# A change to a kernel

A Trainium2 kernel in Tile. Each change is traced through the code before it is run; then its result is given, and at the end why.

## The inputs

From the reference program:

~~~python
D_MODEL = 1024
BATCH = 1
SEQ = 2048
DEPTH = 1
DEC_BATCH = 1
DEC_SEQ = 2048
PAST_LEN = 128
HEAD_DIM = 64
A_HEADS = 8
A_KV_HEADS = 2
A_GROUP = A_HEADS // A_KV_HEADS
B_HEADS = 8
A_WIDTH = A_HEADS * HEAD_DIM
A_KV_WIDTH = A_KV_HEADS * HEAD_DIM
B_WIDTH = B_HEADS * HEAD_DIM
MIX_WIDTH = A_WIDTH + B_WIDTH
WINDOW = 128
A_BLOCK = 128
ROT_DIM = HEAD_DIM // 4
ROPE_THETA = 500000.0
GRID_W = 64
NA_ROWS_MAX = 8
NA_COLS = 16
NA_COL_BLOCK = 16
NA_KEY_COLS = 32
NA_N_COL_BLOCKS = GRID_W // NA_COL_BLOCK
PLE_DIM = 256
EPS = 1e-6
IN_WIDTHS = (A_WIDTH, A_KV_WIDTH, A_KV_WIDTH, A_WIDTH, B_WIDTH, B_WIDTH, B_WIDTH, B_WIDTH)
IN_WIDTH = sum(IN_WIDTHS)
IN_SPLITS = [int(v) for v in np.cumsum(IN_WIDTHS)[:-1]]
kernel_name = 'hymba_style_window_gqa_neighbourhood_encoder'
_drawn_inputs = setup_inputs
def setup_inputs(seed: int = 0) -> dict:
    key = jax.random.key(seed)
    ks = jax.random.split(key, 16)
    f32 = jnp.float32
    nrm = jax.random.normal
    return {
        'x_prompt': nrm(ks[0], (BATCH, SEQ, D_MODEL), f32),
        'x_sample': nrm(ks[1], (DEC_BATCH, DEC_SEQ, D_MODEL), f32),
        'p_prompt': nrm(ks[2], (DEPTH, BATCH, SEQ, PLE_DIM), f32),
        'p_sample': nrm(ks[3], (DEPTH, DEC_BATCH, DEC_SEQ, PLE_DIM), f32),
        'norm_w': 1.0 + 0.02 * nrm(ks[4], (DEPTH, D_MODEL), f32),
        'w_in': nrm(ks[5], (DEPTH, D_MODEL, IN_WIDTH), f32) * D_MODEL ** -0.5,
        'q_norm_a': 1.0 + 0.02 * nrm(ks[6], (DEPTH, HEAD_DIM), f32),
        'k_norm_a': 1.0 + 0.02 * nrm(ks[7], (DEPTH, HEAD_DIM), f32),
        'sink_a': 0.5 * nrm(ks[8], (DEPTH, A_HEADS), f32),
        'q_norm_b': 1.0 + 0.02 * nrm(ks[9], (DEPTH, HEAD_DIM), f32),
        'k_norm_b': 1.0 + 0.02 * nrm(ks[10], (DEPTH, HEAD_DIM), f32),
        'rpb_b': 0.1 * nrm(ks[11], (DEPTH, B_HEADS, 2 * NA_ROWS_MAX - 1, 2 * NA_COLS - 1), f32),
        'w_out': nrm(ks[12], (DEPTH, MIX_WIDTH, D_MODEL), f32) * MIX_WIDTH ** -0.5,
        'w_ple': nrm(ks[13], (DEPTH, PLE_DIM, D_MODEL), f32) * PLE_DIM ** -0.5,
        'w_ple_gate': nrm(ks[14], (DEPTH, D_MODEL, D_MODEL), f32) * D_MODEL ** -0.5,
    }
def setup_inputs(seed=0):
    import zlib
    import numpy as np
    out = dict(_drawn_inputs(seed))
    spreads = {}
    factors = {'norm_w': 8.0,
     'q_norm_a': 8.0,
     'k_norm_a': 8.0,
     'sink_a': 8.0,
     'q_norm_b': 8.0,
     'k_norm_b': 8.0,
     'rpb_b': 8.0,
     'p_prompt': 3.543,
     'p_sample': 3.551,
     'w_ple': 3.537,
     'w_ple_gate': 5.069}
    for name, (base, spread) in spreads.items():
        noise = np.random.default_rng([zlib.crc32(name.encode()), seed]).standard_normal(out[name].shape)
        drawn = base * np.exp(spread * noise) if base else spread * noise
        out[name] = jnp.asarray(drawn.astype(out[name].dtype))
    for name, factor in factors.items():
        out[name] = (out[name] * factor).astype(out[name].dtype)
    return out
~~~

## The kernel

This version passes the check below. Parts that the changes do not touch are left out, as marked.

~~~python
from contextlib import ExitStack
from functools import partial
from itertools import chain, islice
import numpy as np
import concourse.bass as bass
import concourse.tile as tile
from concourse import mybir
from concourse.masks import make_identity
F32 = mybir.dt.float32
F32R = mybir.dt.float32r
AF = mybir.ActivationFunctionType
ALU = mybir.AluOpType
# ... lines 13 to 15 left out
NT = SEQ // 128
KT = DM // 128
HD = 64
NEG = -1.0e30
EPS = 1e-6
ROW_WIN = {0: (0, 12), 1: (4, 15), 2: (12, 15), 3: (20, 12)}
COL_WIN = {0: (0, 24), 1: (8, 32), 2: (24, 32), 3: (40, 24)}
def window(b, cb):
    c0, nc_ = COL_WIN[cb]
    r0, nr = ROW_WIN[b]
    rows = 5 if nr == 15 and nc_ == 24 else 4
    return r0, nr, c0, nc_, rows
def chunks(nr, rows):
    first = list(range(0, nr - rows, rows)) + [nr - rows]
    return [(k, min(rows, z - k)) for k, z in zip(first, first[1:] + [nr])]
def row_type(b):
    return (0, 1, 1, 2)[b]
def col_type(cb):
    return (0, 1, 1, 2)[cb]
def query_rows(b, cb, j):
    r0, nr, _, _, rows = window(b, cb)
    k, n = chunks(nr, rows)[j]
    see = [r for r in range(8) if r0 + k - 7 <= min(max(8 * b + r - 4, 0), 24) <= r0 + k + n - 1]
    return (see[0], max(see[-1] + 1, 4)) if see[0] == 0 else (min(see[0], 4), see[-1] + 1)
def bias_offsets():
    off, pos = {}, 0
    for b in (0, 1, 3):
        for cb in (0, 1, 3):
            _, nr, _, nc_, _ = window(b, cb)
            off[(row_type(b), col_type(cb))] = (pos, nr * nc_)
            pos += 4 * nr * nc_
    return off, pos
BIAS_OFF, BIAS_COLS = bias_offsets()
PSB = {"pj": 3, "sc": 3, "ms": 2}
PSM = {"pt": "sc"}
# ... lines 51 to 63 left out
HOLD = {"wa": 20, "wb": 12, "wp": 0}
TW = 512
NU = SEQ // TW
AHEAD = 5
CP = 2
KB = 23
PLAN_A = (
    (0.04, 1, "sc", 0), (0.08, 1, "sc", 1), (0.11, 1, "sc", 2), (0.12, 1, "rest", 0), (0.14, 1, "sc", 3),
    (0.14, 1, "rest", 1), (0.21, 0, "pt", 0), (0.26, 0, "pt", 1), (0.30, 1, "qcopy", 0), (0.31, 0, "pt", 2),
    (0.32, 1, "exp", 0), (0.33, 1, "turn", 0), (0.33, 1, "turn", 1),
# ... lines 74 to 85 stand in the diff
    (0.00, 1, "sc", 0), (0.01, 0, "po", 0), (0.03, 1, "sc", 1), (0.05, 0, "po", 1), (0.07, 1, "sc", 2), (0.09, 0, "po", 2),
    (0.11, 1, "sc", 3), (0.16, 0, "po", 3), (0.16, 1, "exp", 0), (0.24, 0, "fin", 0), (0.35, 1, "prep", 0),
    (0.64, 1, "pt", 0), (0.73, 1, "pt", 1), (0.82, 1, "pt", 2), (0.91, 1, "pt", 3),
)
# ... lines 90 to 101 stand in the diff
    cp = ctx.enter_context(tc.tile_pool(name="const", bufs=1))
    pp = ctx.enter_context(tc.tile_pool(name="psum", bufs=2, space=bass.MemoryType.PSUM))
    def ptile(shape, tag, name):
        tag = PSM.get(tag, tag)
        return pp.tile(shape, F32, tag=tag, name=name, bufs=PSB[tag])
    main = ctx.enter_context(tc.tile_pool(name="main", bufs=1))
    space = main.tile([128, SB * 512], F32, tag="s", name="s")
    taken = [0]
    def s_tile():
        k = taken[0] % SB
# ... lines 112 to 136 left out
    def copied(src, rows, width):
        n = src.shape[1]
        d = dram.tile([rows, n], F32, tag=src.tensor.name + "_c", name=src.tensor.name + "_c")
        copies.extend((d[128 * j:128 * j + 128, c:c + width], src[128 * j:128 * j + 128, c:c + width])
                      for c in range(0, n, width) for j in range(rows // 128))
        return d
    def split_w(w, raw, sc, pin=lambda ins: ins):
        if sc is not None:
            pin(nc.scalar.activation(w[:, 0], raw, AF.Copy, scale=sc))
            pin(nc.vector.scalar_tensor_tensor(out=w[:, 1], in0=raw, scalar=sc, in1=w[:, 0].bitcast(F32),
                                               op0=ALU.mult, op1=ALU.subtract))
        else:
            pin(nc.scalar.copy(w[:, 0], raw))
            pin(nc.vector.tensor_tensor(out=w[:, 1], in0=raw, in1=w[:, 0].bitcast(F32), op=ALU.subtract))
    jobs, hold, step = [], [0], [2]
    P = tc.keep_in_program_order
    def pump(n=1):
        for _, job in jobs[:n]:
            job()
        del jobs[:n]
    def flush(key):
        pump(max((i + 1 for i, (k, _) in enumerate(jobs) if k == key), default=0))
# ... lines 159 to 162 left out
    def w_block(half, tag, j):
        if half == "p":
            return io["w_ple"][128 * j:128 * j + 128, 512 * tag:512 * tag + 512]
        if half == "o":
            h, c = int(tag[2]) - 1, int(tag[1]) - 1
            return io["w_out"][512 * h + 128 * j:512 * h + 128 * j + 128, 512 * c:512 * c + 512]
        c0 = 1280 + 1024 * half + (512 if tag == "wb" else 0)
        return io["w_in"][128 * j:128 * j + 128, c0:c0 + 512]
    def load_w(half, tag):
        ws = []
        hold[0], step[0] = HOLD[tag], 4
        for j in range(KT):
            w = main.tile([128, 2, 512], F32R, tag=f"{tag}{j}", name=f"{tag}{j}", bufs=1)
            nc.sync.dma_start(w.bitcast(F32), parts_d[half, tag, j])
            ws.append(w)
        return ws
    pre, due = [], []
    def presplit(load, parts=("high", "low")):
        if load:
            if due:
                key, t, slot = due.pop()
                nc.sync.dma_start(parts_d[key], t[:, 0:2].bitcast(F32))
            if to_split and (to_split[0][0] in (0, 1) or combined):
                if not pre:
                    pre.extend([ap.tile([128, 4, 512], F32R, tag="raw", name="pre", bufs=1), 0])
                pre[1] += 1
                due.append((to_split.pop(0), pre[0], 2 + pre[1] % 2))
                key, t, slot = due[0]
                (P if key[0] in ("p", "o") else lambda ins: ins)(nc.sync.dma_start(t[:, slot].bitcast(F32), w_block(*key)))
            else:
                pre.clear()
        elif due:
            key, t, slot = due[0]
            raw, sc = t[:, slot].bitcast(F32), nw[:, key[2]:key[2] + 1]
            if key[0] in ("p", "o"):
                behind(nc.scalar.copy(t[:, 0], raw))
                behind(nc.vector.tensor_tensor(out=t[:, 1], in0=raw, in1=t[:, 0].bitcast(F32), op=ALU.subtract))
            else:
                if "high" in parts:
                    behind(nc.scalar.activation(t[:, 0], raw, AF.Copy, scale=sc))
                if "low" in parts:
                    behind(nc.vector.scalar_tensor_tensor(out=t[:, 1], in0=raw, scalar=sc, in1=t[:, 0].bitcast(F32),
                                                          op0=ALU.mult, op1=ALU.subtract))
    def store_last():
        key, t, slot = due.pop()
        nc.sync.dma_start(parts_d[key], t[:, 0:2].bitcast(F32))
        pre.clear()
    def load_first(st, j, c, n):
        k = st.shape[1]
        nc.sync.dma_start(st[:, :, :n], io["w_in"][128 * j:128 * (j + k), c:c + n].rearrange("(j p) c -> p j c", p=128))
        return [st[:, i, :n] for i in range(k)]
    last_pe = []
    def pinned(ins):
        if last_pe:
            tc.add_manual_dep(ins.ins, last_pe.pop().name,
                              mybir.DependencyInfo(mybir.DependencyClass.NoSync, mybir.DependencyReason.DATA),
                              reason="tensor engine order")
        last_pe.append(ins.ins)
# ... lines 221 to 226 left out
    def tr(out, in_, eye=ident):
        if in_.dtype == F32R:
            pinned(nc.tensor.transpose(out.bitcast(F32R), in_, eye))
        else:
            pinned(nc.tensor.transpose(out, in_, eye.bitcast(F32)))
    def project(ps, xr, w, cost):
        for k in range(KT):
            for i, (a, b) in enumerate(((0, 0), (0, 1), (1, 0))):
                mm(ps, xr[:, a, k, :], w(k, b), k == 0 and i == 0, k == KT - 1 and i == 2)
                yield cost, k == KT - 1 and i == 2
    def softmax(i, ps, n, bias, sm, s=None):
        if s is None:
            s = s_tile()[:, :n]
        nc.vector.tensor_tensor_reduce(out=s, in0=ps[:, :n], in1=bias, scale=1.0, scalar=-3.0e38,
                                       op0=ALU.add, op1=ALU.max, accum_out=sm["mx"][:, i:i + 1])
        sm["s"].append(s)
    def sm_tiles():
        return {"s": [], **{k: ap.tile([128, 4], F32, tag=k, name=k, bufs=3) for k in ("mx", "nm", "den", "rd")}}
    last_ex, gates = [], [0]
    def after(ins, other):
        tc.add_manual_dep(ins.ins, other.name, mybir.DependencyInfo(mybir.DependencyClass.Sync, mybir.DependencyReason.DATA),
                          reason="behind the copies")
    def exps(sm, fct, gs, sink=None, turned=None):
        mx, nm, den, rd, ss = (sm[k] for k in ("mx", "nm", "den", "rd", "s"))
# ... lines 251 to 257 left out
        for n_, i in enumerate((0, 2, 1, 3) if sink is None else range(4)):
            ex = nc.scalar.activation(ss[i], ss[i], AF.Exp, bias=nm[:, i:i + 1], accum_out=den[:, i:i + 1])
            if sink is None:
                last_ex[:] = last_ex[-3:] + [ex.ins]
            if sink is None and (n_ == 0 or turned is not None):
                P(ex)
            if sink is None and turned is not None:
                waiting.append(i)
                for k in waiting[:1] if n_ in (1, 2) else waiting[:] if n_ == 3 else ():
                    to = turned[:, k, :ss[k].shape[-1]]
                    P(nc.scalar.dma_start(to.bitcast(F32), ss[k]))
                    ss[k] = to
# ... lines 270 to 275 left out
            behind(nc.vector.tensor_tensor(out=den, in0=den, in1=es, op=ALU.add))
            nc.vector.reciprocal(out=nm, in_=den)
            nc.gpsimd.tensor_copy(rd, nm)
            nc.gpsimd.tensor_copy(rd[0:64, 1::2], nm[64:128, 0::2])
            nc.gpsimd.tensor_copy(rd[64:128, 0::2], nm[0:64, 1::2])
        else:
            nc.vector.reciprocal(out=rd, in_=den)
        nc.gpsimd.tensor_scalar_mul(rd, rd, fct)
        gates[0] += sink is None
        g2 = ap.tile([128, 4, HD], F32, tag=("g2", "g2r")[gates[0] % 2], name="g2", bufs=1)
        nc.gpsimd.tensor_tensor(out=g2, in0=gs.rearrange("p (h d) -> p h d", h=4),
# ... lines 287 to 298 stand in the diff
        pin(nc.scalar.copy(q1[part][a:a + 64], pqt[a:a + 64]))
        yield True
        pin(nc.vector.tensor_tensor(out=q2[part][a:a + 64], in0=pqt[a:a + 64], in1=q1[part][a:a + 64].bitcast(F32),
                                    op=ALU.subtract))
        nc.gpsimd.tensor_copy(q1[part][z:z + 64], q1[part][a:a + 64])
        yield True
    ab_stack = ctx.enter_context(ExitStack())
    ap = ab_stack.enter_context(tc.tile_pool(name="ab", bufs=1))
    loads = []
    for f in range(2, 6 * NT):
        loads += [("x", f, 0), ("x", f, 1)]
        loads += [("n", f, 0), ("n", f, 1)] if f < 2 * NT else []
    loads, staged = iter(loads), {}
    def load_block(key, tag=None, bufs=None):
        kind, f, i = key
        staged[key] = main.tile([128, 512], F32, tag=tag, name="st" + kind, bufs=bufs) if tag else s_tile()
        if kind == "n":
            s, t = divmod(f, NT)
            src = io["x_n"][s][128 * t:128 * t + 128]
        else:
            src = io["x_a"][f] if f < 2 * NT else io["x_b"][f % (2 * NT)]
        nc.sync.dma_start(staged[key], src[:, 512 * i:512 * i + 512])
    def load_next():
        key = next(loads, None)
        if key is not None:
            load_block(key, "stage", 2)
    xt, stats = {}, {}
    def split(f, i, pin=lambda ins: ins, low=nc.gpsimd):
# ... lines 327 to 330 left out
        raw = staged.pop(("x", f, i)).rearrange("p (k t) -> p k t", k=4)
        hi, lo = (xt[f][:, a, 4 * i:4 * i + 4] for a in range(2))
        pin(nc.scalar.copy(hi, raw))
        low.tensor_tensor(out=lo, in0=raw, in1=hi.bitcast(F32), op=ALU.subtract)
        if f > 1:
            load_next()
    def square(f, i):
# ... lines 338 to 343 left out
        xn = staged.pop(("n", f, i))
# ... lines 345 to 348 left out
        if i == 1:
            for dst, src in copies[:CP] if f >= 2 else ():
                tc.keep_in_program_order(nc.sync.dma_start(dst, src))
                copies.pop(0)
# ... lines 353 to 362 left out
    st = [main.tile([128, 4, 256], F32, tag="p_t", name="ws", bufs=3) for _ in range(2)]
    raws_x, raws_q, raws_g = [], [], []
    for i in range(2):
        load_block(("x", 0, i), "stage", 2)
        raws_x += load_first(st[0][:, 2 * i:2 * i + 2], 2 * i, 0, 256)
    for i in range(2):
        raws_x += load_first(st[1][:, 2 * i:2 * i + 2], 4 + 2 * i, 0, 256)
# ... lines 370 to 372 left out
    raw = ap.tile([128, 4, 512], F32, tag="raw", name="ws", bufs=1)
    raws_q += load_first(raw[:, 0:2], 2, 256, 512)
    raws_q += load_first(raw[:, 2:4], 4, 256, 512)
# ... lines 376 to 394 left out
    blocks = [(half, tag, j) for half in range(2) for tag in ("wa", "wb") for j in range(KT)]
    parts_d = {(half, tag, j): dram.tile([128, 2, 512], F32, tag=f"sp_{half}{tag}{j}", name=f"sp_{half}{tag}{j}")
               for half, tag, j in blocks }
    for half, tag, j in [("p", m, j) for m in range(2) for j in range(2)] + \
            [("o", name, j) for name in ("a11", "a12", "a22") for j in range(4)]:
        parts_d[half, tag, j] = dram.tile([128, 2, 512], F32, tag=f"sp_{half}{tag}{j}", name=f"sp_{half}{tag}{j}")
# ... lines 401 to 406 left out
    for e in range(2):
        rows = slice(64 * e, 64 * e + 64)
        nc.vector.tensor_copy(snk[rows, 0].rearrange("p (a b) -> p a b", b=2),
                              snk_all[rows, e::2].unsqueeze(2).broadcast_to([64, 4, 2]))
    tab = [ap.tile([128, 2, NT, 16], F32, tag="vp", name=f"tab{i}", bufs=3) for i in range(2)]
    halves = []
    for j in range(KT):
        split_w(w_q[j], raws_q[j], nw[:, j:j + 1], halves.append if j == 3 else lambda ins: ins)
    P(nc.vector.tensor_tensor(out=wk[:, 0:1], in0=wkt[:, 0:1], in1=wkt[:, 1:2], op=ALU.mult))
    P(nc.vector.tensor_tensor(out=wk[:, 1:2], in0=wkt[:, 2:3], in1=wkt[:, 3:4], op=ALU.mult))
# ... lines 417 to 427 left out
    mask = ap.tile([128, 320], F32, tag="vp", name="mask", bufs=3)
# ... lines 429 to 433 left out
    q2s = []
# ... lines 435 to 439 left out
    ks_b, w_b, held = [], {}, {}
    v_d = {(half, s, cb): dram.tile([32, COL_WIN[cb][1], 4, 2, HD], F32, tag=f"v_d{half}{s}{cb}", name=f"v_d{half}{s}{cb}")
# ... lines 442 to 457 left out
    def proj_a(f):
# ... lines 459 to 467 left out
        P(nc.vector.tensor_scalar(out=ms, in0=ssq[:, 10:11], scalar1=ssq[:, 11:12], scalar2=1.0 / DM,
                                  op0=ALU.add, op1=ALU.mult))
        P(nc.vector.tensor_scalar(out=ee, in0=ms, scalar1=EPS, scalar2=EPS * EPS, op0=ALU.mult, op1=ALU.add))
# ... lines 471 to 480 left out
        def values():
            P(nc.scalar.activation(vv[:, t, :, 0, :], pv, AF.Copy, scale=y[:, 10:11]))
            P(nc.vector.scalar_tensor_tensor(out=vv[:, t, :, 1, :], in0=pv, scalar=y[:, 10:11],
                                             in1=vv[:, t, :, 0, :].bitcast(F32), op0=ALU.mult, op1=ALU.subtract))
        def rope(v, n, tb):
            r = ap.tile([128, 2, 8, 16], F32, tag="vr_", name="r", bufs=2)
# ... lines 487 to 492 left out
        kt = ap.tile([128, 4, HD], F32, tag="kt", name="kt", bufs=2)
        def roots():
            P(nc.vector.tensor_scalar(out=vr[:, 8:10], in0=ssq[:, 8:10], scalar1=1.0 / HD, scalar2=ee,
# ... lines 496 to 498 left out
        def keys():
            nc.gpsimd.tensor_scalar_mul(y[:, 11:12], y[:, 10:11], 0.5)
            behind(nc.vector.tensor_tensor(out=kt[:, 0:2, :], in0=pk[:, 0:128].rearrange("p (h d) -> p h d", d=HD),
                                           in1=y[:, 8:10].unsqueeze(2).broadcast_to([128, 2, HD]), op=ALU.mult))
# ... lines 503 to 505 left out
        for i, c in enumerate(project(pq, xr, lambda k, b: w_q[k][:, b, :], 215)):
# ... lines 507 to 512 left out
            if i == (PV if f not in last else PC + 5):
                values()
            if i == 5 and 2 < f < 2 * NT - 1:
                presplit(False, ("high",))
            if i == PD and late:
                late.pop()()
# ... lines 519 to 525 left out
        nc.vector.tensor_reduce(out=ssq[:, 0:8], in_=sq.rearrange("p (h d) -> p h d", d=HD), op=ALU.add, axis=AX.X)
        nc.vector.tensor_scalar(out=vr[:, 0:8], in0=ssq[:, 0:8], scalar1=1.0 / HD, scalar2=ee,
                                op0=ALU.mult, op1=ALU.add)
        rsqrt(vr[:, 0:8], y[:, 0:8], 8)
        q = ap.tile([128, 8, HD], F32, tag="qg", name="q", bufs=6)
        def queries():
            behind(nc.vector.tensor_tensor(out=q, in0=pq.rearrange("p (h d) -> p h d", d=HD),
                                           in1=y[:, 0:8].unsqueeze(2).broadcast_to([128, 8, HD]), op=ALU.mult))
            rope(q, 8, 0)
        yield 0, False
        pg = ptile([128, 512], "sc" if f == 1 else "pj", "pg")
        for i, c in enumerate(project(pg, xr, lambda k, b: w_g[k][:, b, :], 215)):
# ... lines 538 to 548 left out
            if i == 7 and t == NT - 1:
                ps = ptile([128, 512], "ms", "pms")
                tr(ps[:NT, :128], ms_a[:, NT * s:NT * s + NT])
# ... lines 552 to 561 left out
        if 1 < f < 2 * NT - 2:
            late.append(gate)
        else:
            gate()
        held[f] = q, gs, y
# ... lines 567 to 571 left out
    def combine():
        for i in range(2):
            for j in range(4):
                r = ap.tile([128, 2, 1024], F32, tag="raw", name="raw", bufs=1)
# ... lines 576 to 588 left out
    def regroup(s):
        rows = ms_d.rearrange("(r k c) -> r k c", k=4, c=16)
        regroups.extend((ms_b[:, i:i + 1], rows[8 * (i // 4):8 * (i // 4) + 8, i % 4, :].rearrange("r c -> c r"))
                        for i in range(NT * s, NT * s + NT))
    regroups = []
    def regroup_next():
        for dst, src in regroups[:2]:
            P(nc.sync.dma_start(dst, src))
# ... lines 597 to 605 left out
    def prep_a(f):
        q = turned_q.get(f, held[f][0])
        pqt = ptile([128, 512], "ms", "pqt")
        halves = pqt.rearrange("p (r x e q) -> p r e x q", r=2, x=2, e=2)
        for i in range(4):
            tr(halves[:, i // 2, i % 2], q[:, 2 * i:2 * i + 2, :].rearrange("p h d -> p (h d)"),
               ident.rearrange("p (x q) -> p x q", x=2))
        q1 = [ap.tile([128, 512], F32R, tag="q1", name="q1", bufs=3) for _ in range(2)]
        q2 = [q2s[f % 2][:, e] for e in range(2)]
        drain(split_q(pqt, q1, q2, 0))
        qrest[f] = split_q(pqt, q1, q2, 1)
        return q1, q2
    p_rot, s2, tn, tna, turned_q = [], [0], [], [], {}
    def turned_a():
        if not tna:
# ... lines 621 to 633 stand in the diff
        left, right = t > 0, t < NT - 1
        span = [(0 if left else 128 - 64 * half, 320 if right else 256 - 64 * half) for half in range(2)]
        sm, pairs, prs, got = sm_tiles(), [], [], {}
        def turn(pair):
            if left and right:
                to = turned_a()[:, 640 * pair:640 * pair + 640]
                nc.sync.dma_start(to.bitcast(F32), pairs[pair])
                pairs[pair] = to
        def sc(i):
            pair, half = divmod(i, 2)
            a, z = span[half]
            c0, n = 128 * t - 128 + 64 * half, z - a
            if half == 0:
                k = 640 * (s2[0] % 4)
                pairs.append(space[:, k:k + 640])
# ... lines 649 to 651 left out
            ps = ptile([128, 512], "sc", "sc")
            for j, q in enumerate(qs[f]):
                mm(ps[:, :n], q[kv][:, 128 * i:128 * i + 128], ks_a[:, kv, c0 + a:c0 + z], j == 0, j == 1)
            softmax(i, ps, n, mask[:, a:z], sm, pairs[pair][:, 320 * half + a:320 * half + z])
            if i == 3:
                got["ex"] = exps(sm, y[:, 11:12], gs[:, 256 * kv:256 * kv + 256],
                                 (snk[:, 0, 4 * kv:4 * kv + 4], snk[:, 1, 4 * kv:4 * kv + 4]))
                next(got["ex"])
        def pt(j):
            pt = ptile([128, 512], "pt", "pt")
            r, c = slice(0, 128), slice(0, 512)
            if j == 0:
                r, c = slice(0 if right else 64, 128 if left else 64), slice(0, 256)
                for pair in range(2):
                    tr(pt[:r.stop, 128 * pair:128 * pair + 128], pairs[pair][:, 256:256 + r.stop])
            else:
                if j == 1:
                    c = slice(0 if left else 256, 512 if right else 256)
                for x in range(c.start // 128, c.stop // 128):
                    half, pair = divmod(x, 2)
                    col = ((0, 512), (128, 384))[j - 1][half]
                    tr(pt[:, 128 * x:128 * x + 128], pairs[pair][:, col:col + 128])
            if not p_rot:
                p_rot.extend(main.tile([128, 2, 512], F32R, tag="p_t", name="pr", bufs=3) for _ in range(3))
# ... lines 676 to 678 left out
            parts = [(r, c, c)] if j else \
                [(slice(64 * x, 64 * x + 64), c, slice(256 * x, 256 * x + 256)) for x, there in enumerate((right, left)) if there]
            for r, c, to in parts:
                nc.scalar.copy(pr[r, 0, to], pt[r, c])
            for r, c, to in parts:
                nc.vector.tensor_tensor(out=pr[r, 1, to], in0=pt[r, c], in1=pr[r, 0, to].bitcast(F32), op=ALU.subtract)
            prs.append(pr)
        def po(j):
            if j == 0:
                got["po"] = ptile([128, 512], "ms", "po")
# ... lines 689 to 691 left out
            for d, c in steps:
                v = vv[:, t + d, kv].rearrange("p a d -> p (a d)")
                for i in range(2):
                    mm(got["po"][:, c], v, prs[j][:, i, c], j == 0 and i == 0 and d == steps[0][0], j == 2 and i == 1)
        def fin(_):
            pgt = ptile([128, 2, 128], "sc", "pgt")
            for i in range(2):
                tr(pgt[:, i, :], sm["g2"][:, 128 * i:128 * i + 128])
            ot = ap.tile([128, 2, 128], F32, tag="ot", name="ot", bufs=2)
            ph2 = got["po"].rearrange("p (x i e q) -> p e x i q", x=2, i=2, e=2)
            oh = ot.rearrange("p i (x q) -> p x i q", x=2)
            for e in range(2):
                a, z = 64 * e, 64 - 64 * e
                nc.scalar.copy(oh[a:a + 64], ph2[z:z + 64, e])
            for e in range(2):
                a = 64 * e
                nc.vector.tensor_tensor(out=oh[a:a + 64], in0=ph2[a:a + 64, e], in1=oh[a:a + 64], op=ALU.add)
# ... lines 709 to 715 stand in the diff
    def keys_b(kt, b, cb):
        pkt = ptile([128, 2, 16, 8], "ms", "pktb")
        for i in range(2):
            tr(pkt[:, i].rearrange("p c r -> p (c r)"), kt[:, 2 * i:2 * i + 2, :].rearrange("p h d -> p (h d)"))
        for e in range(2):
            a, z = 64 * e, 64 - 64 * e
            hi, lo = (ks_b[e][p:p + 64, 8 * b:8 * b + 8, :, 16 * cb:16 * cb + 16].rearrange("p r i c -> p i c r")
                      for p in (a, z))
            nc.scalar.copy(hi, pkt[a:a + 64])
            nc.vector.tensor_tensor(out=lo, in0=pkt[a:a + 64], in1=hi.bitcast(F32), op=ALU.subtract)
    def proj_b(f):
        half, st = divmod(f - 2 * NT, 2 * NT)
        s, j = divmod(st, NT)
        b, cb = divmod(j, 4)
        if f < 2 * NT + 8:
            regroup_next()
        if not ks_b:
            ks_b.extend(big([128, 32, 2, 64], F32R, f"ks_b{e}") for e in range(2))
        w_qk, w_vg = w_b[half]
        xr = xt.pop(f)
        pk = ptile([128, 512], "pj", "pqk")
        for i, c in enumerate(project(pk, xr, lambda k, b: ready("wa", k, w_qk)[:, b, :], 215)):
# ... lines 738 to 748 left out
        nc.vector.tensor_reduce(out=ssq, in_=sq.rearrange("p (h d) -> p h d", d=HD), op=ALU.add, axis=AX.X)
        vr = ap.tile([128, 8], F32, tag="vr", name="vrb", bufs=2)
        y = ap.tile([128, 8], F32, tag="y", name="yb", bufs=4)
        nc.vector.tensor_scalar(out=vr, in0=ssq, scalar1=1.0 / HD, scalar2=ep_b[:, st:st + 1],
                                op0=ALU.mult, op1=ALU.add)
        rsqrt(vr, y, 8)
        qg = ap.tile([128, 2, 4, HD], F32, tag="qg", name="qg", bufs=6)
        kt = ap.tile([128, 4, HD], F32, tag="kt", name="kb", bufs=2)
        def normed():
            for dst, c in ((kt, 4), (qg[:, 0], 0)):
                behind(nc.vector.tensor_tensor(out=dst, in0=pk[:, 64 * c:64 * c + 256].rearrange("p (h d) -> p h d", d=HD),
                                               in1=y[:, c:c + 4].unsqueeze(2).broadcast_to([128, 4, HD]), op=ALU.mult))
        yield 0, False
        pv = ptile([128, 512], "pj", "pvg")
        for i, c in enumerate(project(pv, xr, lambda k, b: ready("wb", k, w_vg)[:, b, :], 215)):
# ... lines 764 to 770 left out
            if i == (KB if f not in last else 10):
                if f < 2 * NT + 2:
                    pending.append((kt, b, cb))
                else:
                    keys_b(kt, b, cb)
        v = ap.tile([128, 4, 2, HD], F32R, tag="sq", name="vb", bufs=2)
        vp = pv[:, 0:256].rearrange("p (h d) -> p h d", d=HD)
        nc.scalar.activation(v[:, :, 0, :], vp, AF.Copy, scale=rs_b[:, st:st + 1])
        nc.vector.scalar_tensor_tensor(out=v[:, :, 1, :], in0=vp, scalar=rs_b[:, st:st + 1],
                                       in1=v[:, :, 0, :].bitcast(F32), op0=ALU.mult, op1=ALU.subtract)
        for w, (c0, ncol) in COL_WIN.items():
            lo, hi = max(c0, 16 * cb), min(c0 + ncol, 16 * cb + 16)
            if lo < hi:
                nc.sync.dma_start(v_d[half, s, w][8 * b:8 * b + 8, lo - c0:hi - c0].rearrange("r c h a d -> c r (h a d)"),
                                  v[8 * (lo - 16 * cb):8 * (hi - 16 * cb)].bitcast(F32).rearrange("p h a d -> p (h a d)"))
        gs = qg[:, 1].rearrange("p h d -> p (h d)")
        nc.scalar.activation(gs, pv[:, 256:512], AF.Tanh, scale=hr_b[:, st:st + 1])
        nc.vector.scalar_tensor_tensor(out=gs, in0=gs, scalar=1.0, in1=pv[:, 256:512], op0=ALU.add, op1=ALU.mult)
        held[f] = qg[:, 0], gs
        for _ in range(0 if f < 2 * NT + 7 else 2 if f % 3 == 0 else 1):
            if next(combining, 0) == 0:
# ... lines 792 to 801 stand in the diff
            a, z = 64 * e, 64 - 64 * e
            nc.scalar.activation(q1[e][a:a + 64], pqt[a:a + 64], AF.Copy, scale=wk[a:a + 64, 1:2])
            nc.vector.scalar_tensor_tensor(out=q2[e][a:a + 64], in0=pqt[a:a + 64], scalar=wk[a:a + 64, 1:2],
                                           in1=q1[e][a:a + 64].bitcast(F32), op0=ALU.mult, op1=ALU.subtract)
            nc.gpsimd.tensor_copy(q1[e][z:z + 64], q1[e][a:a + 64])
        return q1, q2
    bt, ex_of = [], {}
    loaded_b = []
    def load_bias(f, pin=lambda ins: ins):
        half, st = divmod(f - 2 * NT, 2 * NT)
        b, cb = divmod(st % NT, 4)
        if cb == 2:
            return
        off, n = BIAS_OFF[(row_type(b), col_type(cb))]
        if not bt:
            bt.append(big([128, 2, 4, 512], F32, "bias"))
        bt.append(bt[0][:, len(bt) % 2])
        load = pin(nc.sync.dma_start(bt[-1][:, :, :n],
                                     io["bias"][half][:, off:off + 4 * n].rearrange("p (h n) -> p h n", h=4)))
        loaded_b.append(f)
# ... lines 822 to 827 stand in the diff
        b, cb = divmod(j, 4)
        _, gs = held[f]
        r0, nr, c0, ncol, rows = window(b, cb)
        kc, ch = rows * ncol, chunks(nr, rows)
        nch, kn = len(ch), [ncol * n for _, n in ch]
        n = nr * ncol
        if not (loaded_b and loaded_b[-1] == f):
            load_bias(f)
        bias = bt[-1]
        vw = []
        def load_ahead():
# ... lines 839 to 858 stand in the diff
        sm, p_ts, got = sm_tiles(), [], {}
        def sc(h):
            ps = ptile([128, 512], "sc", "scb")
            for j, q in enumerate(qs[f]):
                mm(ps[:, :n].rearrange("p (r c) -> p r c", c=ncol), q[h % 2][:, 128 * (h // 2):128 * (h // 2) + 128],
                   ks_b[h % 2][:, r0:r0 + nr, h // 2, c0:c0 + ncol], j == 0, j == 1)
            softmax(h, ps, n, bias[:, h, :n], sm)
            if h == 3:
                if not tn:
                    tn.append(ap.tile([128, 4, 480], F32R, tag="ev", name="tn", bufs=1))
                got["ex"] = exps(sm, hr_b[:, st:st + 1], gs, turned=tn[0] if copied_(f) else None)
                next(got["ex"])
        def pt(x):
            h = (0, 2, 1, 3)[x]
            pt = ptile([128, 512], "pt", "ptb")
            for j in order:
                c = at[j] - 16 * sees[j][0]
                k0 = ncol * ch[j][0]
                tr(pt[:kc, c:c + 128], sm["s"][h][:, k0:k0 + kc], rowwise)
            p_t = q2s[1] if x == 3 else main.tile([128, 2, 512], F32R, tag="p_t", name="p_t", bufs=3)
            hi, lo, pf = p_t[:kc, 0, :at[-1]], p_t[:kc, 1, :at[-1]], pt[:kc, :at[-1]]
            nc.scalar.copy(hi, pf)
            nc.vector.tensor_tensor(out=lo, in0=pf, in1=hi.bitcast(F32), op=ALU.subtract)
            p_ts.append(p_t)
        def po(x):
            h = (0, 2, 1, 3)[x]
            e, i = h % 2, h // 2
            if i == 0:
                got["po"] = ptile([128, 2, 256], "ms", "pob")
            if x == 0:
                got["ot"] = ap.tile([128, 2, 2, 128], F32, tag="ot", name="otb", bufs=2)
            po, ot = got["po"], got["ot"]
            for j in order[::-1]:
                a, z = sees[j]
                mm(po[:, i, :].rearrange("p (a q) -> p a q", a=2)[:, :, 16 * a:16 * z], vw[j][:kn[j], h, :],
                   p_ts[x][:kn[j], :, at[j]:at[j + 1]], j == order[-1], j == order[0])
            if i == 1:
                a, z = 64 * e, 64 - 64 * e
                pq = po.rearrange("p i (a q) -> p i a q", a=2)
                nc.scalar.copy(ot[a:a + 64], pq[z:z + 64])
                nc.vector.tensor_tensor(out=ot[a:a + 64], in0=pq[a:a + 64], in1=ot[a:a + 64], op=ALU.add)
        def fin(_):
            pgt = ptile([128, 2, 128], "sc", "pgtb")
            for i in range(2):
                tr(pgt[:, i, :], sm["g2"][:, 128 * i:128 * i + 128], rowwise)
            o_t = ap.tile([128, 2, 128], F32, tag="o_t", name="o_tb", bufs=2)
# ... lines 905 to 911 stand in the diff
    ple_d = [dram.tile([128, KT, TW], F32, tag=f"ple_d{n}", name=f"ple_d{n}") for n in range(len(tiles))]
    p_st, p_rs, early = {}, {}, {}
    def load_p(n):
        if n < len(tiles):
            s, u = tiles[n]
            p_st[n] = []
            for k in range(2):
                st = main.tile([128, TW], F32, tag="stage", name="p32", bufs=2)
                nc.sync.dma_start(st, io["p_t"][s][128 * k:128 * k + 128, TW * u:TW * u + TW])
                p_st[n].append(st)
    def split_p(n, later=False):
        t = p_rs[n] = main.tile([128, 2, 2, TW], F32R, tag="xr", name="p_r", bufs=2)
        def job(hi, lo, src):
            nc.scalar.copy(hi, src)
            nc.vector.tensor_tensor(out=lo, in0=src, in1=hi.bitcast(F32), op=ALU.subtract)
        for k, src in enumerate(p_st.pop(n)):
            todo = partial(job, t[:, k, 0], t[:, k, 1], src)
            if later:
                jobs.append((f"p{n}", todo))
# ... lines 931 to 933 left out
    def load_early(name):
# ... lines 935 to 940 left out
        coming.extend((name, *key) for key in keys)
    def load_coming(n=1):
        for name, tag, key in coming[:n]:
            w = main.tile([128, 2, 512], F32R, tag=tag, name=tag, bufs=1)
            nc.sync.dma_start(w.bitcast(F32), parts_d[key])
            early[name].append(w)
# ... lines 947 to 952 left out
    def ple_ahead(n, tail=False):
        load_p(n + 1)
        for m in range(KT):
# ... lines 956 to 961 left out
            for k in range(2):
                w, c = early["p"][2 * (m // 4) + k], 128 * (m % 4)
                for i, (a, b) in enumerate(((0, 0), (0, 1), (1, 0))):
# ... lines 965 to 968 left out
            else:
                if not evs:
                    evs.extend([ap.tile([128, 3, 640], F32, tag="ev", name="ev", bufs=1), 0])
# ... lines 972 to 980 left out
            else:
                made.append((ple_d[n][:, m], ev))
    qs = {}
    def nxt(f):
        if f + 1 < 6 * NT:
            qs[f + 1] = prep_a(f + 1) if f + 1 < 2 * NT else prep_b(f + 1)
    def filler(f):
        gen = proj_a(f) if f < 2 * NT else proj_b(f)
        for n, (cost, last_one) in enumerate(gen):
# ... lines 990 to 996 left out
    def drain(gen, count=10 ** 9):
        for _ in range(count):
            if next(gen, None) is None:
                return
    first = [filler(0), filler(1)]
    for count, w, raws in ((24, (), ()), (24, w_q, raws_q), (10 ** 9, w_g, raws_g)):
        if w is w_q:
            for a, n in ((0, 6), (2, 6), (4, 11)):
                drain(first[0], n)
                for j in range(a, a + 2 if a < 4 else KT):
                    split_w(w_g[j], raws_g[j], nw[:, j:j + 1], P)
            drain(first[0], 1)
            drain(first[1], 24)
            continue
        for gen in first:
            if count > 24 and gen is first[1]:
                drain(gen, 18)
                nxt(-1)
            drain(gen, count)
    def paired(f, n):
        a, b = filler(f), filler(f + 1)
        half, w = (f - 2 * NT) // (2 * NT) + 1, []
        yield from islice(a, n)
        yield from islice(b, n)
        if half < 2:
            w.append(load_w(half, "wa"))
# ... lines 1023 to 1028 left out
        if half == 2:
# ... lines 1030 to 1033 left out
        if half < 2:
            w.append(load_w(half, "wb"))
# ... lines 1036 to 1038 left out
        w_b[half] = w
    stream = chain(*(paired(f, last[f]) if f in last else filler(f) for f in range(2, 6 * NT) if f - 1 not in last),
                   *(ple_ahead(n) for n in range(AHEAD)))
    drain(stream, 24)
    done = 2
    prev = None
    owed = 0
    for f in range(6 * NT):
        in_a = f < 2 * NT
        while done < f + (2 if in_a else 6) and done < 6 * NT:
            drain(stream, 48 - owed)
            owed = 0
            done += 1
        total = 13008 if done < 2 * NT - 1 else 15480 if done < 2 * NT else 10320 if done < 6 * NT else TAIL
        done += 1
        spent = 0
        for kv in range(2 if in_a else 1):
            unit = unit_a(f, kv) if in_a else unit_b(f)
            for part, now, act, i in plan(f, kv):
                at = (kv + part) / (2 if in_a else 1)
                while spent < at * total:
                    spent += next(stream, total)
                if now or prev:
                    (unit if now else prev)[act](i)
# ... lines 1063 to 1080 stand in the diff
        STEPS = ("a11", "a12", "s2", "s1", "s3", "a22", "s4")
        SLOT = {"s2": 0, "s3": 1, "s4": 2, "s1": 3}
        BLOCKS = ((0, 0), (1, 0), (0, 1), (1, 1))
        groups = [(i, g) for i in range(2) for g in range(len(tiles) // 2)]
        n_o = len(groups) // 2
        ws = [{k: early[k] for k in ("a11", "a12", "a22")}, {}]
        def load_q(i, name):
            out = []
            for j in range(4):
                if name[0] == "a":
                    h, m = int(name[2]) - 1, int(name[1]) - 1
                    src = w_gate_c[512 * h + 128 * j:512 * h + 128 * j + 128, 512 * m:512 * m + 512]
                else:
                    src = sums[i][j][:, SLOT[name]]
                tag = {"a11": f"wa{4 + j}", "a12": f"wb{j}", "s4": f"wa{j}", "a22": f"wb{4 + j}"}.get(name, f"{name}{j}")
                pool = main if tag[0] == "w" else op
                w = pool.tile([128, 2, 512], F32R, tag=tag, name=tag, bufs=1)
                raw = w[:, 1].bitcast(F32)
                P(nc.sync.dma_start(raw, src))
                jobs.append((f"{i}{name}", partial(split_w, w, raw, None, P)))
                out.append(w)
            ws[i][name] = out
        raws, opds = {}, {}
        def load_raw(n, i):
# ... lines 1105 to 1108 left out
            t = op.tile([128, 4, TW], F32, tag="raw", name="raw", bufs=5)
            s, b = divmod(2 * g + th, 4)
# ... lines 1111 to 1117 left out
        def each(fn, k, *blocks):
            views = [t[:, k] for t, _ in blocks]
            if any(by_col for _, by_col in blocks):
                views = [v.rearrange("p (c r x) -> p r c x", c=4, x=16) if by_col else
                         v.rearrange("p (r c x) -> p r c x", c=4, x=16) for v, (_, by_col) in zip(views, blocks)]
# ... lines 1123 to 1126 left out
        def combos(n, i, k):
            if i == 0:
                if k == 0:
                    raws[n, 4] = op.tile([128, 4, TW], F32, tag="raw", name="raw", bufs=5), False
# ... lines 1131 to 1137 left out
        def piece(m, k):
            n, i = divmod(m, 7)
# ... lines 1140 to 1142 left out
            if at in (3, 5):
                pair.append(main.tile([128, 2, 2, TW], F32R, tag="xr", name="opd", bufs=2))
# ... lines 1145 to 1159 left out
        def product(m, mi, cols=slice(0, TW)):
            n, i = divmod(m, 7)
            w = ws[groups[n][0]][STEPS[i]]
            key = ("c" if i in (1, 4, 5) else "a", mi)
            if i in (0, 1, 4):
                tag = ("ms" if mi < 2 else "pj") if i == 0 else "sc" if i == 1 or mi < 3 else "pj"
                acc[key] = ptile([128, TW], tag, "acc" + key[0])
            ps, c = acc[key], 128 * mi
            for k in range(4):
                o = opds[m, k]
                for j, (a, b) in enumerate(((0, 0), (1, 0), (0, 1))):
# ... lines 1171 to 1175 left out
        for n, (stage, g) in enumerate(groups):
            for h, t in ((0, 0), (1, 0), (1, 1), (0, 1)) if stage == 0 else ((0, 0), (1, 1), (1, 0), (0, 1)):
                for mi in range(4):
                    src = io["x_r"] if stage == 0 else x1_d
                    to_load += [src[2 * g + t][:, 4 * h + mi]] if stage == 0 else \
                        [ple_d[2 * g + t][:, 4 * h + mi], src[2 * g + t][:, 4 * h + mi]]
        loaded, count = [], [0, 0]
        def load_x():
            if to_load:
# ... lines 1185 to 1187 left out
                P(nc.sync.dma_start(x, to_load.pop(0)))
                loaded.append(x)
        res = {}
        def result(n, i, mi, ps):
# ... lines 1192 to 1195 left out
            if first:
# ... lines 1197 to 1199 left out
                if stage == 0:
                    P(V.tensor_tensor(out=r, in0=ps, in1=loaded.pop(0), op=ALU.add))
# ... lines 1202 to 1226 left out
        def last_result(n, m):
            _, g = groups[n]
# ... lines 1229 to 1242 left out
        drain(ple_ahead(AHEAD, True))
        load_raw(0, 1)
        drain(ple_ahead(AHEAD + 1, True))
        for _ in range(4):
# ... lines 1247 to 1250 left out
        drain(rest, 24)
# ... lines 1252 to 1254 left out
        drain(rest)
        for _ in range(4):
# ... lines 1257 to 1289 left out
def _bias_index():
    parts = []
    qr, qc = np.arange(128) % 8, np.arange(128) // 8
    for b in (0, 1, 3):
        for cb in (0, 1, 3):
            r0, nr, c0, ncol, _ = window(b, cb)
# ... lines 1296 to 1303 left out
def kernel(x_prompt, x_sample, p_prompt, p_sample, norm_w, w_in, q_norm_a, k_norm_a, sink_a,
# ... lines 1305 to 1324 left out
    for half in range(2):
# ... lines 1326 to 1339 left out
    io = {n: nc.dram_tensor(n, a.shape, mybir.dt.from_np(a.dtype), kind="ExternalInput").ap() for n, a in arrays.items()}
    io["y_t"] = nc.dram_tensor("y_t", (2, DM, SEQ), F32, kind="ExternalOutput").ap()
# ... lines 1342 to 1346 left out
~~~

## The check

Each version is built for the chip and then run in the instruction-level simulator with its race detector on. The run must end, and the outputs must be finite and agree with the reference within bounds. A version can fail by a data race, a semaphore race, a deadlock, NaN or inf, wrong values, a read of memory that it has not written, or a refusal by the build. The simulator fills memory that was never written with NaN and refuses most reads of bytes that still belong to an earlier tile. Tile gives a tile its slot at its first write; tiles of one tag take their slots in the order in which the code first writes them, while other ready work may be reordered; a deadlock over slots is found when the kernel is built.

## Change 1, to the kernel above

~~~diff
--- before.py
+++ after.py
@@ -74,12 +74,9 @@
     (0.48, 0, "po", 0), (0.56, 0, "po", 1), (0.64, 1, "prep", 0), (0.66, 0, "po", 2), (0.67, 1, "den", 0), (0.74, 0, "fin", 0),
     (0.75, 1, "gcopy", 0),
 )
-PLAN_L = tuple((part, now or act == "pt", act, i) for part, now, act, i in PLAN_A if act != "pt") + (
-    (0.75, 1, "pt", 0), (0.79, 1, "pt", 1), (0.88, 1, "pt", 2),
-)
 PLAN_B = (
     (0.00, 1, "sc", 0), (0.03, 1, "sc", 1), (0.07, 1, "sc", 2), (0.09, 0, "po", 2), (0.11, 1, "sc", 3), (0.16, 0, "po", 3),
-    (0.16, 1, "exp", 0), (0.24, 0, "fin", 0), (0.35, 1, "prep", 0),
+    (0.16, 1, "exp", 0), (0.24, 0, "fin", 0), (0.35, 1, "prep", 0), (0.44, 1, "ahead", 0),
     (0.45, 1, "pt", 0), (0.52, 1, "pt", 1), (0.60, 1, "pt", 2), (0.66, 1, "po", 0), (0.74, 1, "pt", 3), (0.80, 1, "po", 1),
 )
 PLAN_C = (
@@ -90,12 +87,10 @@
 def copied_(f):
     return 2 * NT <= f and not (4 * NT - 9 <= f < 4 * NT - 5 or f >= 6 * NT - 9)
 def plan(f, kv):
-    def of(k, kv):
-        if k < 2 * NT:
-            return PLAN_L if (k, kv) == (2 * NT - 1, 1) else PLAN_A
-        return PLAN_C if copied_(k) else PLAN_B
-    back = (f, 0) if kv else (max(f - 1, 0), 1)
-    return sorted([x for x in of(*back) if not x[1]] + [x for x in of(f, kv) if x[1]], key=lambda x: x[0])
+    def of(k):
+        return PLAN_A if k < 2 * NT else PLAN_C if copied_(k) else PLAN_B
+    back = f if kv else max(f - 1, 0)
+    return sorted([x for x in of(back) if not x[1]] + [x for x in of(f) if x[1]], key=lambda x: x[0])
 def emit(ctx, tc, io):
     nc = tc.nc
     dram = ctx.enter_context(tc.tile_pool(name="dram", bufs=1, space=bass.MemoryType.DRAM))
@@ -287,12 +282,10 @@
                                 in1=rd.unsqueeze(2).broadcast_to([128, 4, HD]), op=ALU.mult)
         sm["g2"] = g2.rearrange("p h d -> p (h d)")
         yield
-    def turn_gate(sm, issue):
+    def turn_gate(sm):
         g2r = ap.tile([128, 256], F32R, tag="g2r", name="g2r", bufs=1)
-        issue(g2r.bitcast(F32), sm["g2"])
+        nc.sync.dma_start(g2r.bitcast(F32), sm["g2"])
         sm["g2"] = g2r
-    def behind_exps(to, src):
-        P(nc.scalar.dma_start(to, src))
     def split_q(pqt, q1, q2, part):
         a, z = 64 * part, 64 - 64 * part
         pin = P if part else lambda ins: ins
@@ -621,13 +614,8 @@
             tna.append(ap.tile([128, 1920], F32R, tag="ev", name="tna", bufs=1))
         return tna[0]
     def turn_q(f):
-        if f < 2 * NT:
-            to, q = turned_a()[:, 1280:1792].rearrange("p (h d) -> p h d", d=HD), held[f][0]
-            nc.sync.dma_start(to.bitcast(F32), q)
-        else:
-            to = q2s[1][:, :, 384:512]
-            behind_exps(to.bitcast(F32), held[f][0].rearrange("p (i h) d -> p i (h d)", i=2))
-        turned_q[f] = to
+        turned_q[f] = turned_a()[:, 1280:1792].rearrange("p (h d) -> p h d", d=HD)
+        nc.sync.dma_start(turned_q[f].bitcast(F32), held[f][0])
     def unit_a(f, kv):
         s, t = divmod(f, NT)
         _, gs, y = held[f]
@@ -709,7 +697,7 @@
             nc.vector.tensor_tensor(out=ot, in0=pgt, in1=ot, op=ALU.mult)
             nc.sync.dma_start(oa_d[s].rearrange("(i p) q -> p i q", p=128)[:, 2 * kv:2 * kv + 2, 128 * t:128 * t + 128],
                               ot)
-        return {"sc": sc, "turn": turn, "gcopy": lambda _: turn_gate(sm, nc.sync.dma_start) if f < 2 * NT - 1 else None,
+        return {"sc": sc, "turn": turn, "gcopy": lambda _: turn_gate(sm) if f < 2 * NT - 2 else None,
                 "qcopy": lambda _: turn_q(f + 1) if kv == 0 and f + 1 < 2 * NT - 2 else None, "pt": pt, "po": po, "fin": fin, "prep": lambda _: nxt(f) if kv else None,
                 "exp": lambda _: next(got["ex"]), "den": lambda _: next(got["ex"]), "rest": lambda _: None if kv else next(qrest[f])}
     pending = []
@@ -792,10 +780,10 @@
                 combined.append(f)
         yield 0, False
     def prep_b(f):
-        q = turned_q.get(f, held[f][0].rearrange("p (i h) d -> p i (h d)", i=2))
+        q = held[f][0]
         pqt = ptile([128, 256], "ms", "pqtb")
         for i in range(2):
-            tr(pqt[:, 128 * i:128 * i + 128], q[:, i])
+            tr(pqt[:, 128 * i:128 * i + 128], q[:, 2 * i:2 * i + 2, :].rearrange("p h d -> p (h d)"))
         q1 = ap.tile([128, 2, 256], F32R, tag="q1", name="q1b", bufs=3)
         q1, q2 = [q1[:, e] for e in range(2)], [q2s[0][:, e, 256 * (f % 2):256 * (f % 2) + 256] for e in range(2)]
         for e in range(2):
@@ -822,6 +810,26 @@
         k = f - (1 if copied_(f) else 3)
         if copied_(k):
             after(load, ex_of[k])
+    values_of = {}
+    def values(f):
+        half, st = divmod(f - 2 * NT, 2 * NT)
+        s, j = divmod(st, NT)
+        b, cb = divmod(j, 4)
+        r0, nr, _, ncol, rows = window(b, cb)
+        spare, vw = f >= 6 * NT - 8 and f % 2 == 0, []
+        if spare:
+            four = ap.tile([128, 4, 4, 2 * HD], F32R, tag="raw", name="vw4", bufs=1)
+        for j, (k, n) in enumerate(chunks(nr, rows)):
+            v = four[:, j] if spare else \
+                ap.tile([128, 4, 2 * HD], F32R, tag=("vp", "vr_")[j % 2], name="vw", bufs=3 - j % 2)
+            load = nc.sync.dma_start(v[:ncol * n].bitcast(F32).rearrange("p h d -> p (h d)"),
+                                     v_d[half, s, cb][r0 + k:r0 + k + n].rearrange("r c h a d -> (r c) (h a d)"))
+            if f >= 6 * NT - 9:
+                P(load)
+            if copied_(f):
+                after(load, last_ex[2])
+            vw.append(v)
+        return vw
     def unit_b(f):
         half, st = divmod(f - 2 * NT, 2 * NT)
         s, j = divmod(st, NT)
@@ -839,20 +847,10 @@
             if 6 * NT - 9 <= f < 6 * NT - 1:
                 load_bias(f + 1, P)
         def load_values():
-            spare = f >= 6 * NT - 6 and f % 2 == 0
-            if spare:
-                four = ap.tile([128, 4, 4, 2 * HD], F32R, tag="raw", name="vw4", bufs=1)
-            for j in range(nch):
-                v = four[:, j] if spare else \
-                    ap.tile([128, 4, 2 * HD], F32R, tag=("vp", "vr_")[j % 2], name="vw", bufs=3 - j % 2)
-                load = nc.sync.dma_start(v[:kn[j]].bitcast(F32).rearrange("p h d -> p (h d)"),
-                                         v_d[half, s, cb][r0 + ch[j][0]:r0 + sum(ch[j])]
-                                         .rearrange("r c h a d -> (r c) (h a d)"))
-                if f >= 6 * NT - 9:
-                    P(load)
-                if copied_(f):
-                    after(load, last_ex[2])
-                vw.append(v)
+            vw.extend(values_of.pop(f, ()) or values(f))
+        def values_ahead():
+            if 6 * NT - 9 <= f < 6 * NT - 1:
+                values_of[f + 1] = values(f + 1)
         sees = [query_rows(b, cb, j) for j in range(nch)]
         order = sorted(range(nch), key=lambda j: sees[j][1] - sees[j][0])
         at = [16 * sum(z - a for a, z in sees[:j]) for j in range(nch + 1)]
@@ -905,7 +903,7 @@
             nc.gpsimd.tensor_tensor(out=o_t, in0=got["ot"][:, :, 0], in1=got["ot"][:, :, 1], op=ALU.add)
             nc.vector.tensor_tensor(out=o_t, in0=pgt, in1=o_t, op=ALU.mult)
             nc.sync.dma_start(ob_d[s][b, :, 2 * half:2 * half + 2, cb, :], o_t)
-        return {"sc": sc, "pt": pt, "po": po, "fin": fin, "prep": lambda _: nxt(f),
+        return {"sc": sc, "pt": pt, "po": po, "fin": fin, "prep": lambda _: nxt(f), "ahead": lambda _: values_ahead(),
                 "exp": lambda _: (next(got["ex"]), ex_of.update({f: last_ex[-1]}), load_ahead(), load_values())}
     tiles = [(s, u) for s in range(2) for u in range(NU)]
     x1_d = [dram.tile([128, KT, TW], F32, tag=f"x1_d{n}", name=f"x1_d{n}") for n in range(len(tiles))]
@@ -1063,18 +1061,18 @@
             prev = unit
         while spent < total:
             spent += next(stream, total)
-        if f in (2 * NT - 1, 6 * NT - 1):
-            for part, now, act, i in PLAN_L if in_a else PLAN_B:
-                if not now:
-                    if f == 6 * NT - 1:
-                        drain(stream, 4)
-                    prev[act](i)
-            prev = None
         if f == 2 * NT - 1:
             for p in pending:
                 drain(stream, 8)
                 keys_b(*p)
             owed = 16
+        if f in (2 * NT - 1, 6 * NT - 1):
+            for part, now, act, i in PLAN_A if in_a else PLAN_B:
+                if not now:
+                    drain(stream, 4)
+                    owed += 4 if in_a else 0
+                    prev[act](i)
+            prev = None
     drain(stream)
     ab_stack.close()
     with tc.tile_pool(name="c", bufs=1, reuse_waits="tile") as op:
~~~

### Trace

1. Hunks in order.
 - `PLAN_L` goes; `PLAN_B` gains `(0.44, 1, "ahead", 0)`.
 - `plan` uses `PLAN_A` for every A unit.
 - `turn_gate` always issues on `nc.sync`; `behind_exps` goes.
 - `turn_q` loses its B branch.
 - `gcopy` stops at `f < 2 * NT - 2`.
 - `prep_b` reads `held[f][0]` directly.
 - New `values(f)`: tags `vp` (3 bufs), `vr_` (2), `raw` (1), reading DRAM `v_d`; spare from `6 * NT - 8`.
 - `load_values` pops `values_of`; `values_ahead` loads for f + 1.
 - The handover at f = 31 runs pending `keys_b` first, then the delayed actions with `drain(stream, 4)` each.

2. Constants. NT = 16, so A units are f = 0..31 and B units 32..95. `copied_` is false for 55..58 and for 87..95, so `ahead` appears only there. `values_ahead` acts for 87 <= f < 95.

3. Plan change at f = 31, kv = 1. Its `pt` entries have `now` = 0, so they go to the flush with `po` and `fin`: 3 + 3 + 1 = 7 actions. Does the accounting stay positive? Two pending keys give `owed = 16`, seven actions add 28, total 44; `drain(stream, 48 - owed)` takes 4. Closed by that line.

4. Handover and PSUM. `keys_b(32)` and `keys_b(33)` take the two `ms` slots, then `po(0)` needs one. A slot frees when the reads of `pkt` finish, and those write `ks_b`. If `ks_b` took the bytes of `vv`, the copies would wait for the last `po`, which waits for `ms`. The body of `big` is left out, so whether `ks_b` shares bytes with `vv` cannot be settled. `pt` uses `sc`, three slots, released after its copy and subtract; that part closes.

5. Gate and query operands. For f = 30, `sm["g2"]` stays F32, and `tr` takes its `eye.bitcast(F32)` branch. In `prep_b`, `q[:, 2 * i:2 * i + 2, :]` flattened is [128, 128], the same two heads as the old `(i h)` view. The removed B branch of `turn_q` has no printed caller: `qcopy` requires `f + 1 < 2 * NT - 2`. Closed.

6. Slots of `values`. Window rows 12 with step 4 give 3 chunks; 15 with step 4 gives [0, 4, 8, 11], 4 chunks. Two `vp` and two `vr_` are then used. With f + 1 loaded while f still has `po` to run, two non-spare neighbours would want four `vr_`. From 88 on, even f uses `raw`, odd f uses `vp`/`vr_`, so neighbours differ. 87 is odd and 88 spare. Slot counts close. An older `raw` holder is `pre` in `presplit`; the calls that decide when `to_split` empties are left out, so that the earlier claim (unit 87 rather than 90) is free remains open.

7. Who writes `v_d` before `values(f + 1)` reads it? `proj_b` stores `v` after its second `project` loop, so only after all 48 matmul steps of that projection. The window decides which projections are needed.
 - f + 1 = 88: (88 - 32) % 64 = 56 gives half 0 by division 64? `divmod(f - 2 * NT, 2 * NT)` divides by 32: 56 gives half 1, st 24, so s = 1, j = 8, b = 2, cb = 0. `ROW_WIN[2]` is rows 12..26, columns 0..23. Rows 24..26 and columns 16..23 come from b = 3, cb = 1, j = 13, that is projection 93.
 - f + 1 = 89: j = 9, cb = 1, columns 8..39. Columns 32..39 of rows 24..26 come from j = 14, projection 94.
 - f + 1 = 90: columns 24..55, so projection 95.

8. Position of the stream. `drain(stream, 24)` starts with a lead of 24 steps. An A unit's total 13008 matches one A projection (24 × 215 twice plus 2688). At done = 31 the total is 15480: 7848 finishes projection 31, and 7632 / 215 rounds up to 36 steps of projection 32. Each later unit up to 89 adds 10320 = 48 × 215. At unit 32 the drains are 4 + 48 × 3, with 44 already taken, so projections through 37 are done, plus 36 steps of 38. Thus unit f starts with projections through f + 5 complete and about 36 steps of f + 6. Zero-cost yields are handled in omitted lines of `filler`; counting them in `drain` would only shorten the lead.

9. Unit 87. At 0.44 about 22 further steps have run: 36 + 22 = 58 > 48, so projection 93 is complete, its `v_d` stores are in the program, and `values(88)` reads written rows. Closed by the 0.44 position.

10. Unit 88. Projections 94 and 95 come through `paired`: `yield from islice(a, n)` and then `yield from islice(b, n)` before the rest of a. Unit 88 starts 36 steps into the pair; at 0.44 it is 58 steps in. Projection 94 finishes only after its own 48 steps plus n of 95's. Splitting after the `wa` half means n = 24, and completion at 72. The number `last[94]` is left out; only n of about 10 or less would let 94 end by step 58, and such a split would not let `wa` be freed for both projections.

11. Consequence at unit 88. `values(89)` emits `v_d[half, s, cb][r0 + k:r0 + k + n]` for the last chunk (rows 23..26) while projection 94's store for columns 32..39 of rows 24..26 is not yet in the program. Tile records the read with no writer for those bytes, and orders the later store behind it as a write after a read. `values_of.pop(f, ())` then hands unit 89 that tile with no reload. The bytes fetched were never written, so they are NaN.

12. Did the former code avoid this? It loaded at `exp`, 0.16 of unit 89: 36 + 48 + 8 = 92 steps into the pair, past 72. `values(90)` in unit 89 stands at 36 + 48 + 22 = 106 > 96, both projections done. Later values close too. Only 89 falls short.

13. Sync queue. `P(load)` keeps those loads in program order. `values(89)` takes `vp`/`vr_` slots held by unit 87's `po(2)` and `po(3)`; in the sorted plan these fall at 0.09 and 0.16 of unit 88, before 0.44. No cycle follows there.

14. Weighing. The strongest finding is the early read of `v_d` for unit 89: it depends on code order, not on a schedule, and hinges on n = 24 in `paired`. The `raw` holder and the `vv`/`ks_b` sharing are possible deadlocks resting on omitted lines. The forecast is that the run meets a read of DRAM not yet written, whose NaN would otherwise spread into unit 89's output.

Verdict before the run: it reads memory that it has not written, or goes out of bounds (chance of passing: 27 in 100).

### Result

The version produced NaN or inf.

~~~text
NonfiniteError: v_d110_307 has 12288 nan elements, 20%
~~~

## Trying a fix

The message names `v_d110`: half 1, s = 1, cb = 0. NaN are 12288 = 3 rows × 8 columns × 512, 20% of 61440 = 5 × 24 × 512. `window` gives unit 88 `rows` = 5, so its last chunk is rows 22..26; rows 24..26 of columns 16..23 come from projection 93. Step 9 put that projection's end too early. Likely A's first 24 steps cost 2688 in all, so 15480 at `done` = 31 leaves a lead of 24, not 36. At 0.44 of unit 87 that makes 24 + 22 = 46 steps, short of 48. `values_ahead` sets it off. Units 88 and 89 have the same slip: `values(89)` needs 94, `values(90)` needs 95, whose pair holds 96 steps against 72 + 22 = 94. A repair must start after 95; merely moving 0.44 likely cannot serve unit 89.

~~~diff
--- before.py
+++ after.py
@@ -817,5 +817,5 @@
         b, cb = divmod(j, 4)
         r0, nr, _, ncol, rows = window(b, cb)
-        spare, vw = f >= 6 * NT - 8 and f % 2 == 0, []
+        spare, vw = f >= 6 * NT - 6 and f % 2 == 0, []
         if spare:
             four = ap.tile([128, 4, 4, 2 * HD], F32R, tag="raw", name="vw4", bufs=1)
@@ -850,5 +850,5 @@
             vw.extend(values_of.pop(f, ()) or values(f))
         def values_ahead():
-            if 6 * NT - 9 <= f < 6 * NT - 1:
+            if 6 * NT - 6 <= f < 6 * NT - 1:
                 values_of[f + 1] = values(f + 1)
         sees = [query_rows(b, cb, j) for j in range(nch)]
~~~

Unit 90 starts after projection 95, so ahead loads for 91 to 95 read stored rows. Units 88 to 90 load at their own `exp`, as before the change, and `raw` is again claimed from unit 90. Neighbours from 90 on alternate between `raw` and `vp`/`vr_`, and earlier holders end by 0.16, before 0.44. The build passed once, which speaks against a handover deadlock. Left are an ordering knot over the pinned loads and a wrong value or race hidden behind the NaN. Chance of passing: 77 in 100.

The patched version passed the check.

The run confirms the cure: the ahead loads that remain are placed after the stores they read. It does not test the `spare` hunk alone, and the patched version was not run on a chip. Units 88, 89 and 90, three of eight, lose their ahead load. "A repair must start after 95" is too strong: past half of unit 87, 24 + 25 = 49 steps would serve 88. That 0.44 cannot simply move for 89 guesses at `last[94]`.

## Why change 1 failed

The code decides: a prefetch placed before its writer in program order has nothing to wait for. Tile orders a DRAM read behind the stores already emitted, and `proj_b` emits its stores to `v_d` after its last matmul step. Before the change `load_values` ran at each unit's own `exp`, and that position put these stores first. A chip would likewise fetch bytes not yet stored (not run).

The trace in hindsight. A failure was forecast, but at a later read than the one reported and under another name: step 11 blames `values(89)`, while the message fits `values(88)`, and the verdict names an unwritten read where the run reported its NaN. Step 10's idea of a read ahead of its store was right.
Step 8 false: "36 steps of projection 32"; it is 24. That count rests partly on left-out lines of `proj_a`; the printed call of `values()`, which reads `pv` inside the loop over `project(pq, ...)`, and the NaN block both agree with it.
Step 9 false: "36 + 22 = 58 > 48"; it is 46.
Step 10: "58 steps in" is 46.
Step 12 false: "92 steps" is 80 (still past its 72), "106 > 96" is 94, and "Only 89 falls short" fails: 88, 89 and 90 all do.
Step 6 leaves out the 15-row windows of 24 columns, where step 5 gives three chunks.
Step 11's fault follows at 46 < 48 whatever n is; the n = 24 of steps 10 and 14 was a guess. The patched version lacks it. The doubts on `raw` and `ks_b` caused no deadlock: the failing version built and ran.

To carry over. When a load is moved ahead into an earlier unit, recount the producer's progress at that exact point from its true per-step costs, and check that every store covering the rows and columns read is already emitted.
